# A change to a kernel

A Trainium2 kernel in raw Bass. Each change is traced through the code before it is run; then its result is given, and at the end why.

## The inputs

From the reference program:

~~~python
D_MODEL = 1024
BATCH = 1
SEQ = 256
DEPTH = 2
GRID_W = 64
CTX_LEN = 256
HEAD_DIM = 64
A_HEADS = 4
A_VDIM = 2 * HEAD_DIM
A_WIDTH = A_HEADS * A_VDIM
B_HEADS = 8
B_KV_HEADS = 2
B_REP = B_HEADS // B_KV_HEADS
B_WIDTH = B_HEADS * HEAD_DIM
A_Q_COLS = A_HEADS * 2 * HEAD_DIM
A_K_COLS = A_HEADS * 2 * HEAD_DIM
A_V_COLS = A_WIDTH
B_Q_COLS = B_HEADS * HEAD_DIM
B_K_COLS = B_KV_HEADS * HEAD_DIM
B_V_COLS = B_KV_HEADS * HEAD_DIM
IN_COLS = A_Q_COLS + A_K_COLS + A_V_COLS + B_Q_COLS + B_K_COLS + B_V_COLS
IN_SPLITS = (A_Q_COLS,
             A_Q_COLS + A_K_COLS,
             A_Q_COLS + A_K_COLS + A_V_COLS,
             A_Q_COLS + A_K_COLS + A_V_COLS + B_Q_COLS,
             A_Q_COLS + A_K_COLS + A_V_COLS + B_Q_COLS + B_K_COLS)
MIX_WIDTH = A_WIDTH + B_WIDTH
CONV_WIDTH = 3
MLP_HIDDEN = 4 * D_MODEL
ROPE_THETA = 10000.0
ROPE_FREQS = HEAD_DIM // 4
Q_BLOCK = 128
N_EVEN = (DEPTH + 1) // 2
N_ODD = DEPTH // 2
N_MOD = 6
EPS = 1e-6
DEPTH_2 = 1
def setup_inputs(seed=0):
    out = dict(first_inputs(seed))
    for name, value in second_inputs(seed + 1).items():
        if name != "x":
            out[name + "_2"] = value
    return out
def setup_inputs(seed=0):
    import zlib
    import numpy as np
    out = dict(_drawn_inputs(seed))
    spreads = {}
    factors = {'diff_lambda': 8.0,
     'diff_subln_g': 8.0,
     'q_norm_g': 8.0,
     'k_norm_g': 8.0,
     'conv_b': 8.0,
     'moba_q_gain_2': 5.832,
     'moba_k_gain_2': 4.59,
     'ffn_norm_g_2': 8.0,
     'peer_w_q_2': 3.982,
     'peer_sub_keys_2': 3.956,
     'peer_u_2': 4.364,
     'peer_v_2': 3.966}
    for name, (base, spread) in spreads.items():
        noise = np.random.default_rng([zlib.crc32(name.encode()), seed]).standard_normal(out[name].shape)
        drawn = base * np.exp(spread * noise) if base else spread * noise
        out[name] = __import__('jax').numpy.asarray(drawn.astype(out[name].dtype))
    for name, factor in factors.items():
        out[name] = (out[name] * factor).astype(out[name].dtype)
    return out
~~~

## The kernel

This version passes the check below. Parts that the changes do not touch are left out, as marked.

~~~python
from contextlib import ExitStack, contextmanager
import numpy as np
import concourse.bass as bass
from concourse import mybir
F32 = mybir.dt.float32
F32R = mybir.dt.float32r
U32 = mybir.dt.uint32
ALU = mybir.AluOpType
ACT = mybir.ActivationFunctionType
AX_X = mybir.AxisListType.X
P = 128
T = 256
D = 1024
KC = D // P
RING = 4
TRIP = 8
UNIT = 1024
ALPHA = 4.0 ** 0.25
LAM_INIT = 0.2
EPS = 1e-6
HEAD = 64
SCALE = HEAD ** -0.5
N_EXP = 128
TOPK = 16
HID_TILES = 4 * D // P
MASKED = -1e30
TAKEN = -3.0e38
FIRST_GATED = 44
GROUPS = T // 4
HOT_BANKS = ((0, 1), (2, 3))
GATED_UNITS = N_EXP - FIRST_GATED
ADA_UNITS = 48
EARLY_ADA = 8
ASIDE = 2 * ADA_UNITS - 2 * EARLY_ADA
SCALE_DVE = (0, 1, 2, 3, 4)
SCALE_POOL = (5, 6, 7)
SCALE_LOADS = (0, 5, 1, 6, 2, 3, 7, 4)
PROJ_TILES = [(0, 0), (0, 1), (1, 0), (1, 1), (2, 0), None, (3, 0), (3, 1), (4, 0), (4, 1)]
FRONT_PROJ = len(PROJ_TILES)
# ... lines 40 to 50 stand in the diff
    return range(ASIDE_FRONT + sum(ASIDE_PER_MAP[:m]), ASIDE_FRONT + sum(ASIDE_PER_MAP[:m + 1]))
def tile_done(n):
    here, after = PROJ_TILES[n], (PROJ_TILES + [None])[n + 1]
    if here is None or (after is not None and after[0] == here[0]):
        return None
    return here[0]
STAGES = [("ada0", EARLY_ADA), ("proj", N_PROJ), ("attn_out", 8), ("mlp0", 64),
          ("conv_in", 24), ("conv_out", 8), ("mlp1", 64), ("in2_qk", 16), ("in2_v", 8), ("in2_gates", 28),
          ("ret_out", 8), ("moba_out", 4), ("out2", 8), ("peer_q", 16), ("peer_keys", 2),
          ("peer_u", N_EXP), ("peer_v", N_EXP)]
FIRST_UNIT = {}
N_UNITS = 0
for _name, _n in STAGES:
    FIRST_UNIT[_name] = N_UNITS
    N_UNITS += _n
LATE_V = FIRST_UNIT["in2_gates"] + 8
def gate_at(n):
    return FIRST_UNIT["in2_gates"] + (n if n < 8 else n + 4)
PROJ_UNIT = [FIRST_UNIT["proj"] + _n for _n in range(N_PROJ)]
SPLIT_STAGES = ("attn_out", "mlp0", "conv_in", "conv_out", "mlp1",
                "in2_qk", "in2_v", "in2_gates", "ret_out", "moba_out", "out2", "peer_q", "peer_u", "peer_v")
IS_SPLIT = [_name in SPLIT_STAGES for _name, _n in STAGES for _ in range(_n)]
SPLIT_NO = np.cumsum(IS_SPLIT).tolist()
SPLIT_IN_SLOT = [sum(IS_SPLIT[v] for v in range(_u % RING, _u + 1, RING)) for _u in range(N_UNITS)]
PARAM = {}
N_PARAM = 0
for _name, _n in (("c", 16), ("ada_b0", 48), ("ada_b1", 48), ("ln_g", 32), ("ln_b", 32), ("mix_g", 8),
                  ("ffn_g", 8), ("conv_w", 24), ("conv_b", 8), ("subln_g", 1), ("qn_g", 1), ("kn_g", 1),
                  ("mq_g", 1), ("mk_g", 1)):
    PARAM[_name] = N_PARAM
    N_PARAM += _n
CONST = {}
N_CONST = 0
for _name, _n in (("ident", P), ("mean_64", P), ("mean_128", P), ("rot_2d", P), ("rot_1d", P),
                  ("iota", P), ("iota16", TOPK), ("flip", P), ("cos_2d", T), ("sin_2d", T), ("cos_1d", T), ("sin_1d", T)):
    CONST[_name] = N_CONST
    N_CONST += _n
DIST = 384
DEC = 384
SH1, SC1, G1, SH2, SC2, G2 = range(0, 48, 8)
ASIDE_ORDER = [(0, at + k) for at in (G1, SH2, SC2, G2) for k in range(8)]
ASIDE_ORDER += [(1, at + k) for at in (SH1, SC1, G1, SH2, SC2, G2) for k in range(8)]
PAIRED_FROM = ASIDE_FRONT + 8
ASIDE_DONE = sum(ASIDE_PER_MAP) + ASIDE_FRONT
def column_of(k):
    return ASIDE_ORDER[k if k < PAIRED_FROM else k + PAIRED]
def paired_column(k):
    return ASIDE_ORDER[PAIRED_FROM + k]
MIX_ORDER = (4, 5, 6, 7, 0, 1, 2, 3)
MIX_TILES_AT = {4: 1, 5: 2, 6: 3, 7: 4, 0: 5, 1: 5, 2: 6, 3: 6}
TURN_ORDER = (0, 1, 4, 5, 2, 3, 6, 7)
FIRST_ORDER = (0, 4, 1, 5, 2, 6, 3, 7)
TURN_BANKS = (6, 7, 0, 1)
ACT_TILES, RMS_ACT_TILES = 6, 4
GROUP = 4
TAIL = 2
IDLE_PRODUCTS = ((2, 0), (2, 0), (2, 0), (8, 2), (0, 2))
def groups_before(k):
    return range(-(-4 * k // 5), min(GROUPS, -(-4 * (k + 1) // 5)))
def tokens_gated(k):
    return 4 * min(GROUPS, -(-4 * (k + 1) // 5))
EARLY_BANKS = (4, 5)
B_MAPS = 2 * 8
MAPS = B_MAPS + 2 * 4
A_BANKS = (2, 3, 7, 0, 1)
def single_bank(j, i):
    return A_BANKS[(2 * j + i) % len(A_BANKS)]
# ... lines 118 to 124 stand in the diff
    def add(self, k=1):
        self.n += k
        return self.now()
    def now(self):
        return self.n if self.i is None else self.i * self.per + self.n
@contextmanager
def rolled(eng, trips, counts):
    was = {c: c.n for c, _ in counts}
    with eng.Fori(0, trips) as i:
        for c, per in counts:
            c.i, c.per = i, per
        yield i
        for c, per in counts:
            assert c.n - was[c] == per, (c.n, was[c], per)
    for c, per in counts:
        c.i, c.n = None, was[c] + per * trips
def build(nc, stream, x_t, x_rows, ctx_t, params, consts, decay, lam_in, rel_bias, onehot, dist_mask, scale_w, aside_w, c_rows, ln_rows,
          bias_rows, gate_cols, out):
    with ExitStack() as ctx:
        at = {}
        def sb(name, shape, dt=F32):
            t = ctx.enter_context(nc.sbuf_tensor(name, shape, dt))
            at[name] = nc.sbuf_base - 4 * int(np.prod(shape[1:]))
            return t
        def rounded(name, like, shape, skip=0):
            return nc.alloc_sbuf_tensor_at(name, shape, F32R, offset=at[like] + 4 * skip)
        def sem(name):
            return ctx.enter_context(nc.semaphore(name))
        ring = sb("ring", [P, RING, UNIT])
        ring_hi = sb("ring_hi", [P, RING, UNIT], F32R)
        arena = sb("arena", [P, N_EXP * T])
        late = sb("late", [P, 4096])
        resid = sb("resid", [P, 2, D])
        h = sb("h", [P, KC, T])
        par = sb("par", [P, N_PARAM])
        cst = sb("cst", [P, N_CONST])
        mod = [sb(f"mod{l}", [P, 48, 2]) for l in range(2)]
        cact = sb("cact", [P, KC, 2])
        small = sb("small", [P, 160])
        gate_hi = sb("gate_hi", [P, T])
        gate_lo = sb("gate_lo", [P, T])
        ring_lo = rounded("ring_lo", "ring", [P, RING, UNIT])
        arena_r = rounded("arena_r", "arena", [P, 21504])
        late_r = rounded("late_r", "late", [P, 2048])
        h_span = rounded("h_span", "arena", [P, (at["h"] - at["arena"]) // 4 + KC * T])
        def h_part(like, skip=0):
            first = (at[like] - at["arena"]) // 4 + skip
            return h_span[:, first:first + KC * T].rearrange("p (a b) -> p a b", a=KC)
        h_lo = h_part("h")
        gate_r = rounded("gate_r", "gate_lo", [P, T])
        hot2_parts = [rounded("hot2_parts_a", "late", [P, 4, 2 * P], 2048), rounded("hot2_parts_b", "cst", [P, 4, 2 * P], CONST["cos_2d"])]
        hot1 = [rounded("hot1_a", "late", [P, 4, P], 3072), rounded("hot1_b", "cst", [P, 4, P], CONST["mean_64"])]
# ... lines 177 to 183 left out
        def area(at, *shape):
            size = int(np.prod(shape))
            a = arena[:, at:at + size]
# ... lines 187 to 205 left out
        def h_parts(like, skip):
            first = (at[like] - at["arena"]) // 4 + skip
            apart = (at["h"] - at["arena"]) // 4 - first
# ... lines 209 to 226 left out
        hcat = area(0, KC, 2 * T)
        zq = area(4096, 8, T)
        zk = area(6144, 5, 2 * T)
        av = area(8704, 4, 512)
# ... lines 231 to 287 left out
        ps = ctx.enter_context(nc.psum_tensor("ps", [P, 8, 512], F32))
# ... lines 289 to 307 left out
        units_begun = sem("units_begun")
        full = [sem(f"full{b}") for b in range(8)]
        emptied = [sem(f"emptied{b}") for b in range(8)]
# ... lines 311 to 322 left out
        c_all_ready = sem("c_all_ready")
        aside_in = [sem(f"aside_in{k}") for k in range(ASIDE_SLOTS)]
        paired_in = [sem(f"paired_in{k}") for k in range(ASIDE_SLOTS)]
        paired_product = sem("paired_product")
        paired_done = sem("paired_done")
        aside_done = sem("aside_done")
        gate_column = sem("gate_column")
        gate_turned = sem("gate_turned")
        gate_out = [sem(f"gate_out{l}") for l in range(2)]
        sin_ready = sem("sin_ready")
        rstd_ready = sem("rstd_ready")
        h_dve = sem("h_dve")
        h_act = sem("h_act")
        gate_rows_in = [sem(f"gate_rows_in{l}") for l in range(2)]
        x_rows_in = sem("x_rows_in")
        ln_rows_in = [sem(f"ln_rows_in{r}") for r in range(4)]
        tile_ready = sem("tile_ready")
        stat_ready = sem("stat_ready")
        dev_ready = sem("dev_ready")
        scale_ready = sem("scale_ready")
        affine = sem("affine")
        x_ready = sem("x_ready")
        ret_hi_ready = sem("ret_hi_ready")
        ret_lo_ready = sem("ret_lo_ready")
        att_ready = sem("att_ready")
        x_squared = sem("x_squared")
        pool_step = sem("pool_step")
        resid_done = sem("resid_done")
        dve_step = sem("dve_step")
        act_step = sem("act_step")
        squared = sem("squared")
        var_ready = sem("var_ready")
        std_ready = sem("std_ready")
        centred = sem("centred")
        qk_ready = sem("qk_ready")
        nmax_ready = sem("nmax_ready")
        exp_ready = sem("exp_ready")
        attn_ready = sem("attn_ready")
        mix_ready = sem("mix_ready")
        o_ready = sem("o_ready")
        hid_ready = sem("hid_ready")
        relu_done = sem("relu_done")
        hid_hi_ready = sem("hid_hi_ready")
        hid_lo_ready = sem("hid_lo_ready")
        e_hi_ready = sem("e_hi_ready")
        e_lo_ready = sem("e_lo_ready")
        lam_sum = sem("lam_sum")
        mod_cols = sem("mod_cols")
        row_ready = sem("row_ready")
        row_out = sem("row_out")
        dec_in = sem("dec_in")
        block1_done = sem("block1_done")
# ... lines 375 to 380 stand in the diff
        group_copied = sem("group_copied")
        dve_rows = sem("dve_rows")
        stored = sem("stored")
        gate_exp = sem("gate_exp")
        mark = {}
        def at_trip(i, per, value):
            return value if i is None else i * per + value
        def unit_hi(act, u, i=None):
            s = u % RING
            act.wait_ge(landed[s], at_trip(i, 16 * TRIP // RING, 16 * (u // RING + 1)))
            act.activation(ring_hi[:, s, :], ring[:, s, :], ACT.Copy).then_inc(hi_ready, 1)
        def unit_lo(eng, u, i=None):
            s = u % RING
            eng.wait_ge(hi_ready, at_trip(i, TRIP, SPLIT_NO[u]))
            eng.tensor_tensor(ring_lo[:, s, :], ring[:, s, :], ring_hi[:, s, :],
                              ALU.subtract).then_inc(lo_ready[s], 1)
        block = ctx.enter_context(nc.Block())
        @block.tensor
        def _(pe):
            fills = [Count() for _ in range(8)]
            n_squared = Count()
            def start_fill(b):
                if fills[b].i is not None:
                    assert fills[b].n > 0
                if fills[b].n:
                    pe.wait_ge(emptied[b], fills[b].now())
            def unit(u, i=None):
                s = u % RING
                pe.wait_ge(landed[s], at_trip(i, 16 * TRIP // RING, 16 * (u // RING + 1)))
                return ring[:, s, :]
            def split_unit(u, i=None):
                pe.wait_ge(hi_ready, at_trip(i, TRIP, SPLIT_NO[u]))
                return ring_hi[:, u % RING, :], ring_lo[:, u % RING, :]
            def wait_unit_lo(u, i=None):
                pe.wait_ge(lo_ready[u % RING], at_trip(i, TRIP // RING, SPLIT_IN_SLOT[u]))
            def k_tile(u, rhs, bank, i=None, at=0, done=True):
                w = unit(u, i)
                if at == 0:
                    start_fill(bank)
                for kc in range(KC):
                    r = rhs(kc)
                    n = r.shape[-1]
                    m = pe.matmul(ps[:, bank, at:at + n], w[:, kc * P:(kc + 1) * P], r, start=kc == 0, stop=kc == KC - 1)
                    if kc == 0:
                        m.then_inc(units_begun, 1)
                if done:
                    m.then_inc(full[bank], 1)
                    fills[bank].add()
            def h_tile(u, h_hi, bank, i=None):
                w_hi, w_lo = split_unit(u, i)
                start_fill(bank)
                for w, x in ((w_hi, h_hi), (w_hi, h_lo), (w_lo, h_hi)):
                    if w is w_lo:
                        wait_unit_lo(u, i)
                    for kc in range(KC):
# ... lines 436 to 438 left out
                        if begin:
                            m.then_inc(units_begun, 1)
                m.then_inc(full[bank], 1)
                fills[bank].add()
            def h_pair_tile(u, parts, h_hi, bank, i=None):
                w_hi, w_lo = split_unit(u, i)
                start_fill(bank)
                for kc in range(KC):
                    m = pe.matmul(ps[:, bank, :], w_hi[:, kc * P:(kc + 1) * P], parts[kc], start=kc == 0, stop=False,
                                  skip_group_check=True)
                    if kc == 0:
                        m.then_inc(units_begun, 1)
# ... lines 451 to 456 left out
            def keep_busy(bank, n):
                start_fill(bank)
                for _ in range(n):
                    pe.matmul(ps[:, bank, :], const("ident"), cst[:, 0:512], start=True, stop=True)
            n_norm = Count()
            def first_tiles(u, h_hi):
                r = n_norm.n - 1
                for part in range(2):
                    for n in range(2):
# ... lines 466 to 471 left out
                        for kc in FIRST_ORDER:
# ... lines 473 to 476 left out
                            if n == 0 and part == 0 and kc == 0:
                                m.then_inc(units_begun, 1)
                for b in (0, 6, 7, 1):
                    pe.wait_ge(emptied[b], fills[b].now())
                for n in range(2):
                    w_hi, _ = split_unit(u + n)
                    for kc in range(KC):
                        m = pe.matmul(ps[:, 4 + n, 0:T], w_hi[:, kc * P:(kc + 1) * P], h_lo[:, kc, :], start=False,
                                      stop=kc == KC - 1)
                        if n == 1 and kc == 0:
                            m.then_inc(units_begun, 1)
                    m.then_inc(full[4 + n], 1)
                    fills[4 + n].add()
            def rows_product(w, x, tt, halves=(0, 1), start=False, stop=False, begin=False):
                for half in halves:
# ... lines 492 to 494 left out
                    if begin and half == halves[0]:
                        m.then_inc(units_begun, 1)
# ... lines 497 to 527 left out
            def turn_rows():
# ... lines 529 to 542 left out
                keep_busy(6, IDLE_PRODUCTS[n_norm.n][0])
# ... lines 544 to 548 left out
                if n_norm.n >= 3:
                    keep_busy(5, IDLE_PRODUCTS[n_norm.n][1])
# ... lines 551 to 559 left out
            def early_rows(g):
                b = EARLY_BANKS[g]
                start_fill(b)
                for k4 in range(4):
                    w = unit(FIRST_UNIT["ada0"] + 4 * g + k4)
                    for k2 in range(2):
# ... lines 566 to 568 left out
                        if k2 == 0:
                            m.then_inc(units_begun, 1)
# ... lines 571 to 609 left out
                start_fill(b)
                for q in range(4):
                    c = 8 * t + 2 * q
                    for g in range(2):
                        m = pe.matmul(ps[HEAD * g:HEAD * (g + 1), b, q * P:(q + 1) * P],
                                      rstd[:, 0, c + g:c + g + 1].broadcast_to([P, HEAD]), const("ident"),
                                      start=True, stop=True)
                m.then_inc(full[b], 1)
                fills[b].add()
            def value_tile(u, bank, tts):
                w = unit(u)
                if 0 in tts:
                    start_fill(bank)
                for tt in tts:
                    for kc in range(KC):
                        m = pe.matmul(ps[:, bank, tt * P:(tt + 1) * P], hcat[:, kc, tt * P:(tt + 1) * P],
                                      w[:, kc * P:(kc + 1) * P], start=kc == 0, stop=kc == KC - 1)
                        if tt == 0 and kc == 0:
                            m.then_inc(units_begun, 1)
                if 3 in tts:
                    m.then_inc(full[bank], 1)
                    fills[bank].add()
            def key_tile(u, bank, half):
                w = unit(u)
                if half == 0:
                    start_fill(bank)
                for kc in range(4 * half, 4 * half + 4):
                    m = pe.matmul(ps[:, bank, :], w[:, kc * P:(kc + 1) * P], hcat[:, kc, :], start=kc == 0, stop=kc == KC - 1)
                    if kc == 0:
                        m.then_inc(units_begun, 1)
                if half == 1:
                    m.then_inc(full[bank], 1)
                    fills[bank].add()
            def projections():
                for n, tile in enumerate(PROJ_TILES):
                    if tile is None:
                        value_tile(PROJ_UNIT[n], 7, range(4))
                        rotate(2)
                        head_squares(2)
                        continue
                    t, half = tile
                    pair = t != 2
                    if t == 2:
                        pe.wait_ge(h_dve, 2)
                        pe.wait_ge(h_act, 2)
                    k_tile(PROJ_UNIT[n], lambda kc: hcat[:, kc, T if pair else 0:2 * T], 4 + t % 2, at=T * half,
                           done=tile_done(n) is not None)
                    if tile_done(n) in (1, 2):
                        rotate(t - 1)
                        head_squares(t - 1)
                    if tile_done(n) == 3:
                        for k in range(3):
# ... lines 662 to 672 stand in the diff
                if k4 == 0:
                    for tt in range(2):
                        start_fill(b0 + tt)
                w_hi, w_lo = split_unit(u + k4)
                for w, x in ((w_hi, h_hi), (w_hi, h_lo), (w_lo, h_hi)):
                    if w is w_lo:
                        wait_unit_lo(u + k4)
                    for k2 in range(2):
                        kc = 2 * k4 + k2
                        for tt in range(2):
                            begin = w is w_hi and x is h_hi
                            m = pe.matmul(ps[:, b0 + tt, :], x[:, kc, tt * P:(tt + 1) * P],
                                          w[:, k2 * 512:(k2 + 1) * 512], start=begin and kc == 0,
                                          stop=w is w_lo and kc == KC - 1, skip_group_check=True)
                            if begin and k2 == 0 and tt == 0:
                                m.then_inc(units_begun, 1)
                            elif w is w_lo and kc == KC - 1:
                                m.then_inc(full[b0 + tt], 1)
                if k4 == 3:
                    for tt in range(2):
                        fills[b0 + tt].add()
            def h_v_units(u, h_hi, b0):
                for k4 in range(4):
                    h_v_unit(u, k4, h_hi, b0)
            n_attn, n_qk = Count(), Count()
            def attention(n_maps, scores, keys_of, at_t, values, early=None, late_part=None):
                for m in range(n_maps + 2):
                    if m < n_maps:
                        scores(m)
                    if early is not None:
                        early(m)
                    if m >= 3 and m % 2 == 1:
                        pe.wait_ge(emptied[4], fills[4].now())
                        pe.wait_ge(emptied[5], fills[5].now())
                        values(m // 2 - 1)
                    if 1 <= m <= n_maps:
                        k = m - 1
                        b = 4 + k % 2
                        pe.wait_ge(attn_ready, n_attn.add())
                        start_fill(b)
                        for kt in range(keys_of(k)):
                            t = pe.transpose(ps[:, b, kt * P:(kt + 1) * P], at_t(k, kt), const("ident"))
                        t.then_inc(full[b], 1)
                        fills[b].add()
                    if late_part is not None:
                        late_part(m)
            pe.wait_ge(h_dve, 1)
            pe.wait_ge(h_act, 1)
            projections()
            pe.wait_ge(qk_ready, n_qk.add())
            def scores_a(j):
                hd, qt = divmod(j, 2)
                for i in range(2):
                    r = slice(HEAD * i, HEAD * (i + 1))
                    b = single_bank(j, i)
                    one(b, zq[r, hd, qt * P:(qt + 1) * P], zk[r, hd, :], ps[:, b, :])
            def values_a(hd):
                b = 6
                start_fill(b)
                for kt in range(4):
                    m = pe.matmul(ps[:, b, 0:T], av[:, kt, hd * P:(hd + 1) * P], attn_t[:, hd % 2, kt, :],
                                  start=kt == 0, stop=kt == 3)
                m.then_inc(full[b], 1)
                fills[b].add()
            def scores_b(m):
                hd, qt = divmod(m, 2)
                jt, g = divmod(hd, 2)
                r = slice(HEAD * g, HEAD * (g + 1))
                one(m % 2, zq[r, 4 + jt, qt * P:(qt + 1) * P], zk[r, 4, :], ps[:, m % 2, :])
            def values_b(hd):
                g = hd % 2
                b = 6
                if g == 0:
                    start_fill(b)
                for kt in range(4):
                    m = pe.matmul(ps[HEAD * g:HEAD * (g + 1), b, 0:T], bv[:, kt, HEAD * g:HEAD * (g + 1)],
                                  attn_t[:, hd % 2, kt, :], start=kt == 0, stop=kt == 3)
                if g == 1:
                    m.then_inc(full[b], 1)
                    fills[b].add()
            def turn_gates(l):
                pe.wait_ge(gate_column, l + 1)
                start_fill(2)
                for k, at_col in enumerate((G1, G2)):
                    m = pe.transpose(ps[0:KC, 2, k * P:(k + 1) * P], mod[l][:, at_col:at_col + KC, 0], const("ident"))
                m.then_inc(full[2], 1)
                fills[2].add()
            def head_o_squares(f):
                pe.wait_ge(squared, n_squared.add())
                start_fill(6)
                for q in range(4):
                    m = pe.matmul(ps[:, 6, q:q + 1], sq[:, 2 * f + q // 2, (q % 2) * P:(q % 2 + 1) * P], const("mean_128", 1),
                                  start=True, stop=True)
                m.then_inc(full[6], 1)
                fills[6].add()
            def spread_o_roots(f):
                pe.wait_ge(rstd_ready, 2 + f)
                start_fill(6)
                for q in range(4):
                    t = pe.matmul(ps[:, 6, q * P:(q + 1) * P], rstd[:, 1 - f, q:q + 1].broadcast_to([P, P]),
                                  const("ident"), start=True, stop=True)
                t.then_inc(full[6], 1)
                fills[6].add()
# ... lines 776 to 791 stand in the diff
                    turn_gates(0)
                if m >= 4 and m % 2 == 0:
                    hd = m // 2 - 2
                    pe.wait_ge(emptied[4], fills[4].now())
                    pe.wait_ge(emptied[5], fills[5].now())
                    if hd < 8:
                        values_b(hd)
                    else:
# ... lines 800 to 805 stand in the diff
                    pe.wait_ge(attn_ready, n_attn.add())
                    start_fill(b)
                    for kt in range(4):
                        t = pe.transpose(ps[:, b, kt * P:(kt + 1) * P], attn[:, m % 2, kt * P:(kt + 1) * P],
                                         const("ident"))
                    t.then_inc(full[b], 1)
                    fills[b].add()
                    mark["map_turned", m - 2] = fills[b].n
                if m == MAPS:
                    head_o_squares(0)
                if m == MAPS + 2:
                    spread_o_roots(0)
            def parts_tile(parts, x_hi, x_lo, col, bank, u, begin):
                w_hi, w_lo = parts
                start_fill(bank)
                n_kc = x_hi.shape[1]
                for w, x in ((w_hi, x_hi), (w_hi, x_lo), (w_lo, x_hi)):
                    if w is w_lo:
                        wait_unit_lo(u)
                    for kc in range(n_kc):
                        first = w is w_hi and x is x_hi and kc == 0
                        m = pe.matmul(ps[:, bank, 0:T], w[:, col(kc):col(kc) + P], x[:, kc, :], start=first,
                                      stop=w is w_lo and kc == n_kc - 1)
                        if first and begin:
                            m.then_inc(units_begun, 1)
                m.then_inc(full[bank], 1)
                fills[bank].add()
            def out_rows(stage, x_hi, x_lo, order, ready_at):
                def ready(kc):
                    return lambda: pe.wait_ge(tile_ready, ready_at(kc))
                for b in range(4):
                    start_fill(b)
                for n in range(KC - GROUP):
                    kc = order[n]
                    rows_unit(FIRST_UNIT[stage] + n, x_hi[:, kc, :], x_lo[:, kc, :], ready(kc), lambda: None, first=n == 0)
                    if stage == "attn_out" and n == 1:
                        head_o_squares(1)
                    if stage == "attn_out" and n == 2:
                        spread_o_roots(1)
                last = order[KC - GROUP:]
                rows_group(FIRST_UNIT[stage] + KC - GROUP, [x_hi[:, kc, :] for kc in last], [x_lo[:, kc, :] for kc in last],
                           [ready(kc) for kc in last], [lambda: None] * GROUP)
            out_rows("attn_out", mix_hi, mix_lo, MIX_ORDER, lambda kc: MIX_TILES_AT[kc])
            n_hid = Count()
            def mlp(l):
                u0 = FIRST_UNIT[f"mlp{l}"]
                def hid_waits():
                    n = n_hid.add()
                    return (lambda: pe.wait_ge(hid_hi_ready, n)), (lambda: pe.wait_ge(hid_lo_ready, n))
                def down_up(j, i=None):
                    wait_hi, wait_lo = hid_waits()
                    rows_unit(u0 + 4 + 2 * j, hid_hi[:, j % 4, :], hid_lo[:, j % 4, :], wait_hi, wait_lo, i, first=j == 0)
# ... lines 858 to 972 left out
            def scores_m(m):
                hd, qt = divmod(m, 2)
# ... lines 975 to 985 left out
            def values_m(hd):
                jt, g = divmod(hd, 2)
# ... lines 988 to 1018 left out
            for un in range(2):
                w = unit(FIRST_UNIT["peer_keys"] + un)
                for tt in range(2):
                    for g4 in range(2):
                        b = 2 * tt + g4
                        start_fill(b)
                        for q in range(4):
# ... lines 1026 to 1028 left out
                            if tt == 0 and g4 == 0 and q == 0:
                                m.then_inc(units_begun, 1)
# ... lines 1031 to 1095 left out
        def _(act):
# ... lines 1097 to 1144 left out
            for c, src in enumerate((h, z)):
                act.wait_ge((x_in, ctx_in)[c], 16)
                for kc in range(4, KC):
                    m = act.activation(hcat[:, kc, (1 - c) * T:(2 - c) * T], src[:, kc, :], ACT.Identity,
# ... lines 1149 to 1227 left out
            def evac_ab(k, b):
                hd, qt = divmod(k, 2)
# ... lines 1230 to 1234 left out
            for m in range(MAPS + 2):
                if m < B_MAPS:
                    exp_b(m)
                elif m < MAPS:
# ... lines 1239 to 1257 left out
                if m == MAPS - 1:
                    o_squares(0)
                if m == MAPS:
                    roots(4)
                if m >= MAPS:
                    unit_hi(act, FIRST_UNIT["attn_out"] + m - MAPS)
# ... lines 1264 to 1298 left out
            def norm_to_h(scale, bias_, h_hi, u_next, rms=False):
# ... lines 1300 to 1322 left out
                def high_parts(tt, ks):
                    full_at = mark["turned", r, tt]
                    for kc in ks:
# ... lines 1326 to 1331 left out
                        elif kc % 2 == 1:
# ... lines 1333 to 1359 left out
            def mlp(l):
# ... lines 1361 to 1368 left out
                if l == 0:
                    for j in range(31):
# ... lines 1371 to 1373 left out
                        if 0 <= j - ASIDE_FROM + 2 < ASIDE_MLP:
                            aside_load(ASIDE_DONE + j - ASIDE_FROM + 2)
# ... lines 1376 to 1473 left out
            def exp_m(m):
                hd, qt = divmod(m, 2)
# ... lines 1476 to 1479 left out
            def evac_m(k, b):
                hd, qt = divmod(k, 2)
# ... lines 1482 to 1563 left out
        def _(dve):
# ... lines 1565 to 1571 left out
            def filled(b):
                dve.wait_ge(full[b], reads[b].add())
# ... lines 1574 to 1587 left out
            def mod_columns(l, bank, at):
                filled(bank)
                dve.tensor_tensor(mod[l][:, bass.ds(at, 4), :], ps[:, bank, 0:8].rearrange("p (a b) -> p a b", b=2),
                                  par[:, bass.ds(PARAM[f"ada_b{l}"] + at, 4)].unsqueeze(2).broadcast_to([P, 4, 2]),
# ... lines 1592 to 1615 left out
            for c, src in enumerate((h, z)):
                dve.wait_ge((x_in, ctx_in)[c], 16)
                for kc in range(4):
                    m = dve.tensor_scalar(hcat[:, kc, (1 - c) * T:(2 - c) * T], src[:, kc, :], sc1p[:, kc, c:c + 1],
# ... lines 1620 to 1625 left out
            filled(7)
# ... lines 1627 to 1636 left out
            def rope(b, zs, n, cos, sin):
                filled(b)
# ... lines 1639 to 1645 left out
            def variance(b, n=512):
                k = n_rstd.add()
                filled(b)
# ... lines 1649 to 1667 left out
            def rope_products(t):
# ... lines 1669 to 1674 left out
                else:
                    b = filler_bank(t - 5)
                    filled(b)
# ... lines 1678 to 1691 left out
                elif t >= 5:
# ... lines 1693 to 1696 left out
            def rope_sum(t):
                b = rotation_bank(t)
                filled(b)
# ... lines 1700 to 1704 left out
            def scale_heads(t):
                b = (3, 1, 0)[t]
                filled(b)
# ... lines 1708 to 1711 left out
            for n in range(FRONT_PROJ):
# ... lines 1713 to 1717 left out
                if n == 5:
                    filled(7)
# ... lines 1720 to 1747 left out
            def max_a(j):
                for i in range(2):
                    b, c = single_bank(j, i), 2 * (j % 2) + i
                    filled(b)
# ... lines 1752 to 1766 left out
            def values_a(hd):
                b = 6
                filled(b)
                dve.tensor_copy(o_a[:, hd, :], ps[:, b, 0:T]).then_inc(emptied[b], 1)
            def max_b(m):
                b, c = m % 2, m % 4
                filled(b)
# ... lines 1774 to 1779 left out
                dve.tensor_scalar(attn[:, m % 2, :], ps[:, b, :], inv[:, c:c + 1], None,
                                  ALU.mult).then_inc(attn_ready, 1)
                dve.wait_ge(attn_ready, n_at.add())
                dve.sem_inc(emptied[b], 1)
            def values_b(hd):
                if hd % 2 == 0:
                    return
                filled(6)
                split_tile(ps[:, 6, 0:T], mix_hi[:, 4 + hd // 2, :], mix_lo[:, 4 + hd // 2, :])
                dve.sem_inc(emptied[6], 1)
            flat_o = o_a.rearrange("p a b -> p (a b)")
            flat_hi, flat_lo = mix_hi.rearrange("p a b -> p (a b)"), mix_lo.rearrange("p a b -> p (a b)")
            n_tile = Count()
            def split_tile(src, hi, lo):
                step(dve.tensor_copy(hi, src))
                settle()
                dve.tensor_tensor(lo, src, hi, ALU.subtract).then_inc(tile_ready, 1)
                dve.wait_ge(tile_ready, n_tile.add())
            def norm_o(f):
                c = slice(512 * f, 512 * (f + 1))
                filled(6)
                step(dve.scalar_tensor_tensor(out=ps[:, 6, :], in0=flat_o[:, c], scalar=gsub, in1=ps[:, 6, :],
                                              op0=ALU.mult, op1=ALU.mult))
                settle()
                split_tile(ps[:, 6, :], flat_hi[:, c], flat_lo[:, c])
                dve.sem_inc(emptied[6], 1)
            def gates_turned(l):
                filled(2)
                dve.tensor_copy(g_rows[l][0:KC, :, 0:P], ps[0:KC, 2, 0:2 * P].rearrange("p (a b) -> p a b", a=2)).then_inc(
                    gate_turned, 1)
                dve.wait_ge(gate_turned, l + 1)
                dve.sem_inc(emptied[2], 1)
            def o_roots():
                inverse_root(n_rstd.n, 4)
                dve.sem_inc(rstd_ready, 1)
            for m in range(MAPS + 3):
                if m < B_MAPS:
                    max_b(m)
                elif m < MAPS:
                    max_a(m - B_MAPS)
                if 1 <= m <= B_MAPS:
                    norm_b(m - 1)
                elif B_MAPS < m <= MAPS:
                    if m == MAPS:
                        dve.wait_ge(full[4 + (m - 3) % 2], mark["map_turned", m - 3])
                    norm_a(m - 1 - B_MAPS)
                if m % 2 == 0 and 2 <= m <= 10:
                    rope_sum(3 + m // 2)
                if m % 2 == 0 and 2 <= m <= 8:
                    rope_products(4 + m // 2)
                if m == 10:
                    dve.wait_ge(emptied[2], reads[2].n)
# ... lines 1832 to 1840 stand in the diff
                if m == 14:
                    gates_turned(0)
                if m < B_MAPS:
                    for k in aside_at_map(m):
                        aside_column(k)
                if m >= 4 and m % 2 == 0:
                    hd = m // 2 - 2
                    if hd < 8:
                        values_b(hd)
                    else:
                        values_a(hd - 8)
                    if hd in (9, 11):
                        dve.wait_ge(emptied[6], reads[6].n)
                        dve.sem_inc(o_ready, 1)
                if m == MAPS:
                    variance(6, 4)
                if m == MAPS + 1:
                    o_roots()
            norm_o(0)
            variance(6, 4)
            o_roots()
            norm_o(1)
            def wait_branch(name):
                dve.wait_ge(emptied[4], mark[name][0])
                dve.wait_ge(emptied[5], mark[name][1])
            def fold(ln, md, sc, sh):
                g, b = param("ln_g", 8 * ln, 8), param("ln_b", 8 * ln, 8)
                step(dve.tensor_scalar(exps, mod[md][:, sc:sc + 8, 0], 1.0, None, ALU.add))
                settle()
                step(dve.tensor_tensor(gs, g, exps, ALU.mult))
                step(dve.tensor_tensor(bs, b, exps, ALU.mult))
                settle()
                step(dve.tensor_tensor(bs, bs, mod[md][:, sh:sh + 8, 0], ALU.add))
            n_cent, n_norm, n_dev, n_x = Count(), Count(), Count(), Count()
            def halves(a, tt, half):
                return a[:, tt, half * 512:(half + 1) * 512]
            def summed_row(tt, half, gate, between=None):
                b = 2 * tt + half
                filled(b)
                step(dve.tensor_tensor(ps[:, b, :], ps[:, b, :], gate[:, half * 512:(half + 1) * 512], ALU.mult))
                settle()
                if between is not None:
                    between()
                kw = {} if tt else {"accum_out": row_total[:, half:half + 1]}
                step(dve.scalar_tensor_tensor(out=ps[:, b, :], in0=halves(resid, tt, half), scalar=ALPHA, in1=ps[:, b, :],
                                              op0=ALU.mult, op1=ALU.add, **kw))
                if tt:
                    settle()
                    step(dve.bn_stats(out=bn[:, tt, half, :], in_=ps[:, b, :]))
            def mean_of_row0():
                settle()
                dve.tensor_scalar(neg_mean, row_total[:, 0:1], row_total[:, 1:2], -1.0 / D, ALU.add, ALU.mult).then_inc(
# ... lines 1893 to 1999 left out
            def split_hidden(u0):
# ... lines 2001 to 2012 left out
                if u0 == FIRST_UNIT["mlp0"]:
                    for j in range(3, 31):
                        hidden(j)
                        unit_lo(dve, u0 + 2 * j)
                        if 0 <= j - ASIDE_FROM < ASIDE_MLP:
                            aside_column(ASIDE_DONE + j - ASIDE_FROM)
                    hidden(31)
                    if 31 - ASIDE_FROM < ASIDE_MLP:
                        aside_column(ASIDE_DONE + 31 - ASIDE_FROM)
# ... lines 2022 to 2119 left out
            for v in range(2):
                for tt in range(2):
                    b = 2 * v + tt
                    filled(b)
# ... lines 2124 to 2134 left out
            for f in range(4):
                dst = flat_z[:, 2048 + 512 * f:2048 + 512 * (f + 1)]
                b = 2 + f % 2
                filled(b)
# ... lines 2139 to 2141 left out
            def ret_copy(hd):
                b = 6 + hd % 2
                filled(b)
                dve.tensor_copy(ret[:, hd, :], ps[:, b, 0:T]).then_inc(emptied[b], 1)
            for hd in range(8):
                b = hd % 4
                filled(b)
# ... lines 2149 to 2157 left out
            for f in range(4):
                filled(6 + f % 2)
# ... lines 2160 to 2171 left out
            for f in range(4):
                c = slice(512 * f, 512 * (f + 1))
                b = 2 + f % 2
                filled(b)
# ... lines 2176 to 2179 left out
            def max_m(m):
                hd, qt = divmod(m, 2)
                nk = P * (qt + 1)
                filled(m % 4)
# ... lines 2184 to 2195 left out
            def values_m(hd):
# ... lines 2197 to 2199 left out
                filled(6 + jt % 2)
# ... lines 2201 to 2236 left out
            def block2_x(tt, half):
                b = 2 * tt + half
                filled(b)
# ... lines 2240 to 2244 left out
            for un in range(2):
                for tt in range(2):
                    for g4 in range(2):
                        b = 2 * tt + g4
                        filled(b)
# ... lines 2250 to 2310 left out
            for a, dst in enumerate((i1_t, i2_t)):
                filled(6 + a)
                dve.tensor_copy(dst, ps[:, 6 + a, 0:T]).then_inc(emptied[6 + a], 1)
            filled(6)
# ... lines 2315 to 2485 left out
        def _(sp):
# ... lines 2487 to 2490 left out
            with sp.Fori(1, N_UNITS // RING) as r:
                for s in range(RING):
                    sp.wait_ge(units_begun, r * RING + (s + 2 - RING))
                    load(r * RING + s, s)
            for v in range(N_UNITS // RING * RING, N_UNITS):
                sp.wait_ge(units_begun, v + 2 - RING)
# ... lines 2497 to 2526 left out
    half = HEAD // 2
# ... lines 2528 to 2581 left out
def _aside(a):
    columns = [w.T.reshape(ADA_UNITS, P, D) for w in a["ada_w"]]
    return (np.ascontiguousarray(columns[0][SC1:SC1 + 8]),
            np.ascontiguousarray(np.stack([columns[l][at] for l, at in ASIDE_ORDER])))
# ... lines 2586 to 2594 left out
def kernel(**inputs):
# ... lines 2596 to 2600 left out
    at = 0
    for p in parts:
        stream[at:at + len(p)] = p
        at += len(p)
    assert at == N_UNITS
# ... lines 2606 to 2627 left out
~~~

## The check

Each version is built for the chip and then run in the instruction-level simulator with its race detector on. The run must end, and the outputs must be finite and agree with the reference within bounds. A version can fail by a data race, a semaphore race, a deadlock, NaN or inf, wrong values, a read of memory that it has not written, or a refusal by the build. The simulator fills memory that was never written with NaN and refuses most reads of bytes that still belong to an earlier tile.

## Change 1, to the kernel above

~~~diff
--- before.py
+++ after.py
@@ -40,11 +40,11 @@
 N_PROJ = 18
 ASIDE_SLOTS = 3
 ASIDE_PER_PROJ = [0, 1, 1, 2, 2, 2, 2, 2, 2, 2]
-ASIDE_PER_MAP = [2, 1] * 8
+ASIDE_PER_MAP = [2, 1] * 3 + [1] * 10
 ASIDE_FRONT = sum(ASIDE_PER_PROJ)
-ASIDE_MLP = 24
+ASIDE_MLP = 29
 PAIRED = 16
-ASIDE_FROM = 8
+ASIDE_FROM = 3
 def aside_after(n):
     return range(sum(ASIDE_PER_PROJ[:n]), sum(ASIDE_PER_PROJ[:n + 1]))
 def aside_at_map(m):
@@ -118,7 +118,11 @@
 def rotation_bank(t):
     return 6 if t <= 3 else 2
 def filler_bank(f):
-    return (3, 7)[f % 2]
+    return (3, 7, 3, 7, 3, 7, 6, 3)[f]
+FILLER_AT = {**{m: m for m in range(8)}, 8: 8, 10: 9, 12: 10, 14: 11, 17: 12, 19: 13, 24: 14, 25: 15}
+VALUES_COPIED_AT = {12: 4, 16: 5, 26: 7}
+SPARE_HALF = 6
+SPARE_COPIED_AT = {18: 0, 20: 1}
 class Count:
     def __init__(self):
         self.n, self.i, self.per = 0, None, 0
@@ -375,6 +379,8 @@
         sdec_ready = sem("sdec_ready")
         topk_done = sem("topk_done")
         half_found = sem("half_found")
+        spare_full = sem("spare_full")
+        spare_emptied = sem("spare_emptied")
         iota_ready = sem("iota_ready")
         hot_ready = sem("hot_ready")
         unit_gated = sem("unit_gated")
@@ -662,11 +668,25 @@
                             spread_roots(k)
                     if tile_done(n) == 4:
                         rotate(3)
+            def spare_value_half(u, half):
+                w = unit(u)
+                if half == 1:
+                    pe.wait_ge(spare_emptied, 1)
+                for tt in (2 * half, 2 * half + 1):
+                    at = T + (tt % 2) * P
+                    for kc in range(KC):
+                        m = pe.matmul(ps[:, 6, at:at + P], hcat[:, kc, tt * P:(tt + 1) * P],
+                                      w[:, kc * P:(kc + 1) * P], start=kc == 0, stop=kc == KC - 1)
+                        if tt == 0 and kc == 0:
+                            m.then_inc(units_begun, 1)
+                m.then_inc(spare_full, 1)
             def filler_half(m):
-                f, half = divmod(m, 2)
+                f, half = divmod(FILLER_AT[m], 2)
                 u = PROJ_UNIT[FRONT_PROJ + f]
                 if f < 4:
                     key_tile(u, filler_bank(f), half)
+                elif f == SPARE_HALF:
+                    spare_value_half(u, half)
                 else:
                     value_tile(u, filler_bank(f), (2 * half, 2 * half + 1))
             def h_v_unit(u, k4, h_hi, b0):
@@ -776,16 +796,15 @@
             for m in range(MAPS + 3):
                 if m == 2:
                     keep_busy(6, 3)
-                if m >= MAPS and m % 2 == 0:
-                    keep_busy(3, 2 if m == MAPS else 1)
                 if m < B_MAPS:
                     scores_b(m)
-                    filler_half(m)
                 elif m < MAPS:
                     if m == B_MAPS:
                         pe.wait_ge(qk_ready, n_qk.add())
                         values_at = fills[3].n, fills[7].n
                     scores_a(m - B_MAPS)
+                if m in FILLER_AT:
+                    filler_half(m)
                 if m in (1, 3, 5, 7, 9):
                     rotate(4 + m // 2)
                 if m == 13:
@@ -800,6 +819,10 @@
                         if hd == 8:
                             pe.wait_ge(emptied[3], values_at[0])
                             pe.wait_ge(emptied[7], values_at[1])
+                        if hd == 10:
+                            pe.wait_ge(spare_emptied, 2)
+                        if hd == 11:
+                            pe.wait_ge(emptied[3], fills[3].n)
                         values_a(hd - 8)
                 if 2 <= m < MAPS + 2:
                     b = 4 + m % 2
@@ -1832,9 +1855,14 @@
                     dve.sem_inc(qk_ready, 1)
                     step(add_bias(0, G1, KC, 8))
                     add_bias(0, G2, KC, ASIDE_FRONT + 8, 8).then_inc(gate_column, 1)
-                if m % 2 == 0 and 10 <= m <= 16:
-                    hd = m // 2 - 5
-                    b = filler_bank(hd)
+                if m in SPARE_COPIED_AT:
+                    half, hd = SPARE_COPIED_AT[m], SPARE_HALF - 4
+                    dve.wait_ge(spare_full, half + 1)
+                    dve.tensor_copy(av[:, 2 * half:2 * half + 2, hd * P:(hd + 1) * P],
+                                    ps[:, 6, T:2 * T].rearrange("p (a b) -> p a b", a=2)).then_inc(spare_emptied, 1)
+                if m in VALUES_COPIED_AT:
+                    hd = VALUES_COPIED_AT[m] - 4
+                    b = filler_bank(VALUES_COPIED_AT[m])
                     filled(b)
                     dve.tensor_copy(av[:, :, hd * P:(hd + 1) * P], ps[:, b, :].rearrange("p (a b) -> p a b", a=4)).then_inc(
                         emptied[b], 1)
~~~

### Trace

1. Hunks in order.
- `ASIDE_PER_MAP`, `ASIDE_MLP` and `ASIDE_FROM` move aside columns from the maps to mlp0.
- `filler_bank` becomes a table. `FILLER_AT`, `VALUES_COPIED_AT`, `SPARE_HALF` and `SPARE_COPIED_AT` set the iteration of each filler half and copy.
- Semaphores `spare_full` and `spare_emptied` are new.
- `spare_value_half` writes `ps[:, 6, T:2T]`, and `filler_half` maps m through the table.
- The PE map loop drops `keep_busy(3, ...)` at m=24 and 26, and issues fillers after the scores.
- PE gains waits at hd 10 and hd 11.
- DVE copies the spare halves from bank 6 at m=18 and 20, and whole tiles at m=12, 16 and 26.

2. Do the aside totals still agree? `[2,1]*3 + [1]*10` has 16 entries and sums to 9+10=19; the old sum was 24. `ASIDE_MLP` goes from 24 to 29. With `ASIDE_FRONT` = 16 the total is 16+19+29=64, equal to the old 16+24+24. Adding 16 paired columns gives 80 = `ASIDE`. In mlp0, columns are taken at j=3..30 as offsets 0..27, and after `hidden(31)` as offset 28. ACT loads at `j - 3 + 2`, so offsets 0..28 load at j=1..29, inside `range(31)`. By the end of m=5 the maps have taken 9 columns, as before, so SC2 of layer 0 (indices 16..23) is reached at the same time. The counts close. The slot waits of `aside_load` are left out.

3. Does the ring survive the late fillers? `proj` starts at unit 8, so fillers are units 18..25 and attn_out starts at 26. A load of v waits for `units_begun` of v-2. Unit 26 needs 24 begun, reached with unit 23 at m=12. Unit 27 needs 25, reached at m=17. Unit 28 needs 26, reached at m=24. ACT's `unit_hi` for units 26, 27 and 28 is at m=24, 25 and 26, and PE reaches unit 25 without needing them. Each unit increments once: `key_tile` only for kc=0, and both value forms only for tt=0. The Trainium skill (TensorE page) has matmuls complete in program order, so the overwritten slot was finished. The load of 28 into slot 0 follows unit 25's begin, after all of unit 24. This holds.

4. Bank 3 and bank 7 fills against reads. Bank 3 fills: f0 (done m=1), f2 (m=5), f4 (m=10), then scores at j=0, 3 and 5 (m=16, 19, 21), then f7 (m=24 and 25). DVE reads: m=2, m=6, `VALUES_COPIED_AT` 12, then max at m=16, 19 and 21, then 26. Bank 7 fills: f1, f3, f5 (m=14), then j=1, 3 and 6; DVE reads f5 at m=16, before j=1 at m=17. The orders match. f7's `start_fill(3)` needs the emptying of j=5, due in norm_a(5) at m=22. At m=26 PE waits for `emptied[3]` and DVE supplies it with the copy before `values_a(3)`. DVE needs only `full[3]` from m=25 there, so no cycle. `values_at` at m=16 includes f4 and f5, which covers av columns 0 and 1 at hd=8 and 9.

5. Spare semaphore values. Half 0 at m=17 raises `spare_full` to 1; the DVE copy at m=18 raises `spare_emptied` to 1; half 1 at m=19 waits for 1 and raises `spare_full` to 2; the copy at m=20 raises `spare_emptied` to 2; hd=10 at m=24 waits for 2. Each has one producer, and nothing circular appears. The read operand is PSUM and the output is SBUF, both legal for DVE. Columns T:2T hold two 128-wide blocks, matching `[P, 2, P]`.

6. Does `start=True` on the spare tile damage bank 6? PE's order is values_b(6) at m=16 into partitions 0..63, columns 0:T; spare half 0 at m=17; values_b(7) at m=18 into partitions 64..127. Starting clears written bits over the bank but not data. The hd=6 group has stopped and every later group begins with its own start. Numbers survive.

7. Are bank 6 accesses on different engines kept apart? At m=17 PE writes after `start_fill(6)` of hd=6 had waited for the previous DVE read, and no DVE read of bank 6 is due yet. That instance is quiet.

8. At m=18 PE runs `scores_a(2)`, no filler, then `pe.wait_ge(emptied[4], ...)`, `pe.wait_ge(emptied[5], ...)` and `values_b(7)`. The last has g=1, so it makes no `start_fill`, and writes `ps[64:128, 6, 0:T]`. DVE at m=18 runs max_a(2), norm_a(1), then `dve.wait_ge(spare_full, 1)` and the copy of `ps[:, 6, T:2 * T]` on all 128 partitions. What orders the two? PE waits for no `spare_emptied` before values_b(7). Its waits on `emptied[4]` and `emptied[5]` concern transposes through map 15, normalised by DVE at m=16. DVE's copy needs `spare_full` 1 from m=17 and, earlier, the full banks of `scores_a(2)`, which PE issues before values_b(7). `filled(6)` for hd=7 comes only after the copy. Neither direction has an edge. Columns are disjoint, but bank 6 and the quadrants of partitions 64..127 are shared.

9. Does disjointness by column excuse it? The Trainium skill (PSUM page) says a TensorE write and a VectorE access of one bank and quadrant at the same time raise `PSUM_COLLISION`, even at disjoint columns, and asks for guards by bank and quadrant. So step 8 is a real conflict.

10. The neighbours repeat it. At m=19 half 1 waits only for `spare_emptied` 1, incremented at m=18 before DVE's values_b(7) reads `ps[:, 6, 0:T]` in `split_tile`; PE writes bank 6 over all partitions while that read may run. At m=20 PE's values_a(0) does `start_fill(6)`, which needs the emptying after hd=7, then writes bank 6; the DVE copy of half 1 waits only for `spare_full` 2 and has no order against it, since PE's next `spare_emptied` wait is at hd=10.

11. Late reads of `hcat` (up to m=25 instead of 15) would clash with any buffer laid over arena 0..4095. `zq` starts at 4096 and av at 8704; the placements of `attn`, `o_a` and `sq` are left out, so nothing is concluded. The late av write at m=26 touches column block 3 only, read after the hd=11 wait.

12. Weighing. Counts, ring and deadlock checks close. What remains is bank 6 shared between PE writes and DVE reads, unordered at m=18, 19 and 20, met first at m=18. The bytes never overlap, so values would agree if only bytes were compared; judged by bank, it is a PSUM conflict. The forecast is a data race, first between values_b(7) and the copy of spare half 0.

Verdict before the run: it fails with a data race (chance of passing: 30 in 100).

### Result

The version failed with a data race.

~~~text
PsumBankConflict: PSUM bank conflict (core 0): DVE READ(ps) and the earlier PE WRITE(ps) both use PSUM bank 6, partitions 64-95, and nothing orders them: the earlier instruction is PE instruction #409 and engine DVE is only synchronized with PE instructions through #405.
Prior Instruction I-626 :  PE Matmult out=[dt.float32@ps_set+265216:[[4096, 64], [1, 256]]] in=[dt.float32@arena_set+16128:[[32768, 128], [1, 256]], dt.float32@arena_set+11200:[[32768, 128], [1, 64]]] start_tensor_calc=False stop_tensor_calc=True tile_size=(128, 64) tile_position=(0, 64)  update:S[full6]++1
Current Instruction I-11609 : DVE TensorCopy wait:S[spare_full]>=1 out=[dt.float32@arena_set+8960:[[32768, 128], [512, 2], [1, 128]]] in=[dt.float32@ps_set+3328:[[4096, 128], [1, 256]]]  update:S[spare_emptied]++1
~~~

## Trying a fix

Step 8 found it: PE #409, `values_b(7)`, writes bank 6 through `ps_set+265216` (partition 64, column 0), while DVE copies spare half 0 from `ps_set+3328` (bank 6, column T), ordered only through PE #405. Step 10 names both neighbours; all three crossings need an edge from DVE back to PE.

~~~diff
--- before.py
+++ after.py
@@ -672,5 +672,5 @@
                 w = unit(u)
                 if half == 1:
-                    pe.wait_ge(spare_emptied, 1)
+                    start_fill(6)
                 for tt in (2 * half, 2 * half + 1):
                     at = T + (tt % 2) * P
@@ -814,4 +814,6 @@
                     pe.wait_ge(emptied[4], fills[4].now())
                     pe.wait_ge(emptied[5], fills[5].now())
+                    if hd == 7:
+                        pe.wait_ge(spare_emptied, 1)
                     if hd < 8:
                         values_b(hd)
@@ -820,5 +822,4 @@
                             pe.wait_ge(emptied[3], values_at[0])
                             pe.wait_ge(emptied[7], values_at[1])
-                        if hd == 10:
                             pe.wait_ge(spare_emptied, 2)
                         if hd == 11:
~~~

Bank 6 now alternates: spare half 0, its copy, `values_b(7)`, its split, spare half 1, its copy, `values_a(0)`. Each wait names a DVE step of the same or the previous iteration, and PE has already issued the scores that DVE needs there, so no cycle is expected. The wait at hd 8 still covers the read at hd 10. The main risk is a second fault that the conflict hid, such as a buffer laid over `hcat` and written before m=25. Chance of passing: 77 in 100.

The patched version passed the check.

The run confirms that the three waits order bank 6 and end the run with agreeing values; the patched version was not run on a chip. It cures the fault. PE now waits for DVE's copies before `values_b(7)` and `values_a(0)`, and for its split before spare half 1, so that overlap is given up; the moved fillers stay. No run tested one edit alone. The expected absence of a cycle also rested on the left-out body of `norm_a`.

## Why change 1 failed

The deciding rule is the one that the message and the PSUM page of the Trainium skill give: order by bank and quadrant, not by column. Before the change, bank 6 had only one kind of tenant in these iterations. The two halves of a `values_b` pair shared one `start_fill(6)`, and DVE read the bank only after the second, so `values_b(7)` needed no wait of its own. A DVE read placed between the halves removed that protection.

A chip would be harmed if the two accesses overlapped in time: the PSUM page gives `PSUM_COLLISION` and wrong reads even for disjoint columns.

The trace in hindsight. The forecast was right. Step 8 decided it, naming the pair in the message, and step 9 gave the rule.

Step 3 is false in "ACT's `unit_hi` for units 26, 27 and 28 is at m=24, 25 and 26": that loop is `range(MAPS + 2)`, so m ends at 25 and it converts only units 26 and 27.

The further conflicts of step 10, at m=19 and m=20, are real by the code, though the message does not reach them. The patched version orders both, with `start_fill(6)` before half 1 and `spare_emptied` 2 before `values_a(0)`.

Step 4 rested on the left-out body of `norm_a`, and step 2 left the slot waits of `aside_load` open. Step 11 left the `hcat` overlay open; the pass of the patched version, which keeps fillers until m=25, speaks against a fault there.

To carry over. When new work borrows the unused columns of a PSUM bank under separate semaphores, check every access to that bank and quadrant against every access to it by another engine (here PE writes against DVE reads), especially writes that skip `start_fill`. Disjoint columns do not order them.
